# A change to a kernel

A Trainium2 kernel in Tile. Each change is traced through the code before it is run; then its result is given, and at the end why.

## The inputs

From the reference program:

~~~python
D_MODEL = 1024
BATCH = 1
SEQ = 512
DEPTH = 2
HEAD_DIM = 64
A_GROUPS = ((128, 1), (512, 4), (2048, 16))
A_N_GROUPS = 3
A_HEADS_PER_GROUP = 8
A_HEADS = A_N_GROUPS * A_HEADS_PER_GROUP
A_QKV_WIDTH = A_HEADS * HEAD_DIM
A_WIDTH = A_HEADS_PER_GROUP * HEAD_DIM
A_Q_BLOCK = 64
B_Q_HEADS = 8
B_KV_HEADS = 2
B_WIDTH = B_Q_HEADS * HEAD_DIM
B_KV_WIDTH = B_KV_HEADS * HEAD_DIM
B_Q_BLOCK = 128
GRID_W = 64
ROPE_THETA = 10000.0
REL_BUCKETS = 32
REL_MAX_DISTANCE = 1024
LN_EPS = 1e-5
QK_EPS = 1e-6
NEG_INF = -1e30
DEEPNORM_ALPHA = float((2 * DEPTH) ** 0.25)
DEEPNORM_BETA = float((8 * DEPTH) ** -0.25)
SPLITS = (A_QKV_WIDTH, A_QKV_WIDTH, A_QKV_WIDTH, A_WIDTH,
          B_WIDTH, B_KV_WIDTH, B_KV_WIDTH, B_WIDTH, 2 * D_MODEL)
SPLIT_POINTS = tuple(int(v) for v in np.cumsum(SPLITS)[:-1])
IN_WIDTH = int(sum(SPLITS))
kernel_name = "hybrid_dilated_gqa_gated_encoder"
_drawn_inputs = setup_inputs
def setup_inputs(seed: int = 0) -> dict:
    key = jax.random.key(seed)
    ks = jax.random.split(key, 16)
    f32 = jnp.float32
    D = D_MODEL
    x = jax.random.normal(ks[0], (BATCH, SEQ, D), f32)
    c = jax.random.normal(ks[1], (BATCH, D), f32)
    rel_table = 0.2 * jax.random.normal(ks[2], (REL_BUCKETS, A_HEADS), f32)
    ln_g = 1.0 + 0.02 * jax.random.normal(ks[3], (DEPTH, D), f32)
    ln_b = 0.02 * jax.random.normal(ks[4], (DEPTH, D), f32)
    w_ada = jax.random.normal(ks[5], (DEPTH, D, 3 * D), f32) * (D ** -0.5)
    b_ada = 0.02 * jax.random.normal(ks[6], (DEPTH, 3 * D), f32)
    col_scale = np.concatenate([
        np.full((n,), DEEPNORM_BETA if i in (2, 6) else 1.0, np.float32)
        for i, n in enumerate(SPLITS)])
    w_in = jax.random.normal(ks[7], (DEPTH, D, IN_WIDTH), f32) * (D ** -0.5) * jnp.asarray(col_scale)
    b_gate = 0.02 * jax.random.normal(ks[8], (DEPTH, 2 * D), f32)
    q_norm_g = 1.0 + 0.02 * jax.random.normal(ks[9], (DEPTH, HEAD_DIM), f32)
    k_norm_g = 1.0 + 0.02 * jax.random.normal(ks[10], (DEPTH, HEAD_DIM), f32)
    w_pa = jax.random.normal(ks[11], (DEPTH, A_WIDTH, D), f32) * (A_WIDTH ** -0.5) * DEEPNORM_BETA
    w_pb = jax.random.normal(ks[12], (DEPTH, B_WIDTH, D), f32) * (B_WIDTH ** -0.5) * DEEPNORM_BETA
    w_o = jax.random.normal(ks[13], (DEPTH, D, D), f32) * (D ** -0.5) * DEEPNORM_BETA
    return {"x": x, "c": c, "rel_table": rel_table, "ln_g": ln_g, "ln_b": ln_b,
            "w_ada": w_ada, "b_ada": b_ada, "w_in": w_in, "b_gate": b_gate,
            "q_norm_g": q_norm_g, "k_norm_g": k_norm_g, "w_pa": w_pa, "w_pb": w_pb, "w_o": w_o}
def setup_inputs(seed=0):
    import zlib
    import numpy as np
    out = dict(_drawn_inputs(seed))
    spreads = {}
    factors = {'rel_table': 8.0,
     'b_ada': 8.0,
     'b_gate': 64.0,
     'q_norm_g': 64.0,
     'k_norm_g': 64.0,
     'w_pa': 3.082}
    for name, (base, spread) in spreads.items():
        noise = np.random.default_rng([zlib.crc32(name.encode()), seed]).standard_normal(out[name].shape)
        drawn = base * np.exp(spread * noise) if base else spread * noise
        out[name] = __import__('jax').numpy.asarray(drawn.astype(out[name].dtype))
    for name, factor in factors.items():
        out[name] = (out[name] * factor).astype(out[name].dtype)
    return out
~~~

## The kernel

This version passes the check below. Parts that the changes do not touch are left out, as marked.

~~~python
from collections import deque
from contextlib import ExitStack
import numpy as np
import concourse.bass as bass
import concourse.tile as tile
from concourse import mybir
from concourse._compat import with_exitstack
from concourse.masks import make_identity
F32 = mybir.dt.float32
F32R = mybir.dt.float32r
AF = mybir.ActivationFunctionType
OP = mybir.AluOpType
AX = mybir.AxisListType
S, D, DEPTH = 512, 1024, 2
NIN = 8448
AQ, AK, AV, AZ = 0, 1536, 3072, 4608
BQ, BK, BZ, GL = 5120, 5632, 5888, 6400
ALPHA = float((2 * DEPTH) ** 0.25)
NEG = -1e30
NG = 40
RATE = 1.1
WARM = (6, 6)
_STAT = {}
@with_exitstack
def trunk_kernel(ctx, tc, x, c, rel_table, ln_g, ln_b, w_ada, b_ada, w_in, b_gate,
                 q_norm_g, k_norm_g, w_pa, w_pb, w_o, rope, buckets, out):
    nc = tc.nc
    pe, act, dve, pool, sp = nc.tensor, nc.scalar, nc.vector, nc.gpsimd, nc.sync
    def dram(t, off, ap):
        return bass.AP(tensor=t.tensor, offset=t.offset + off, ap=ap)
    one = ctx.enter_context(tc.tile_pool(name="one", bufs=1))
    ring = ctx.enter_context(tc.tile_pool(name="ring", bufs=2))
    psum = ctx.enter_context(tc.tile_pool(name="psum", bufs=1, space=bass.MemoryType.PSUM))
    dsc = ctx.enter_context(tc.tile_pool(name="dsc", bufs=1, space=bass.MemoryType.DRAM))
    ctx.enter_context(tc.manual_schedule())
    MUL, ADD, SUB = OP.mult, OP.add, OP.subtract
    uid = [0]
    def fresh(p):
        uid[0] += 1
        return f"{p}{uid[0]}"
    class Slots:
        def __init__(self, pool_, tag, n, shape):
            self.pool, self.tag, self.shape = pool_, tag, shape
            self.free_ = deque(range(n))
            self.slot = {}
            self.low = n
        def get(self, dt=F32, shape=None):
            i = self.free_.popleft()
            self.low = min(self.low, len(self.free_))
            n = fresh(self.tag)
            t = self.pool.tile(shape or self.shape, dt, tag=f"{self.tag}_{i}", name=n)
            self.slot[id(t)] = (i, t)
            return t
        def put(self, *ts):
            for t in ts:
                i, _ = self.slot.pop(id(t))
                self.free_.append(i)
    G = Slots(one, "g", NG, [128, 512])
    B1 = Slots(psum, "b", 4, [128, 512])
    def big(tag):
        return psum.tile([128, 1024], F32, tag=tag, name=fresh(tag))
    def tmp4(tag="s"):
        return ring.tile([128, 1024], F32, tag=tag, name=fresh(tag))
    def mm(o, l, r, start, stop):
        pe.matmul(o, l, r, start=start, stop=stop, skip_group_check=True)
    class Stream:
        RAW = 5
        def __init__(self):
            self.loads, self.jobs, self.ready = deque(), deque(), deque()
            self.out = 0
            self.raws = {}
        def add(self, key, raws):
            for k, r in enumerate(raws):
                self.loads.append((key, k, r))
        def prefetch(self):
            while self.loads and self.out < self.RAW:
                key, k, aps = self.loads.popleft()
                t = ring.tile([128, 4, 256], F32, tag="raw", bufs=self.RAW, name=fresh("raw"))
                for dst, src in aps:
                    sp.dma_start(t[:, dst[0]:dst[1], dst[2]:dst[3]], src)
                self.raws[key, k] = t
                self.out += 1
        def taken(self, key, k):
            del self.raws[key, k]
            self.out -= 1
    W = Stream()
    def chunk_aps(mat, n, c0):
        def half(k0):
            return [((0, 4, 0, 256), dram(mat, k0 * 128 * n + c0, [[n, 128], [128 * n, 4], [1, 256]]))]
        return half
    def w_chunk(key, mat, n, c0):
        h = chunk_aps(mat, n, c0)
        return key, [h(0), h(4)]
    def ada_piece(l, cols, k0):
        aps = []
        for s, c0 in enumerate(cols):
            aps.append(((0, 4, s * 128, s * 128 + 128),
                        dram(w_ada[l], k0 * 128 * 3 * D + c0, [[3 * D, 128], [128 * 3 * D, 4], [1, 128]])))
        return aps
    ada_cols = {}
    for g in range(8):
        ada_cols[g] = (g * 128, D + g * 128)
    for g in range(4):
        ada_cols[8 + g] = (2 * D + g * 256, 2 * D + g * 256 + 128)
    hi_lo = {}
    def split_piece(key, p):
        if p == 0:
            hi = ring.tile([128, 8, 256], F32R, tag="wh", name=fresh("wh"))
            lo = ring.tile([128, 8, 256], F32R, tag="wl", name=fresh("wl"))
            hi_lo[key] = (hi, lo)
        hi, lo = hi_lo[key]
        raw = W.raws[key, p // 2]
        s, d = slice(2 * (p % 2), 2 * (p % 2) + 2), slice(2 * p, 2 * p + 2)
        act.activation(hi[:, d], raw[:, s], AF.Copy)
        dve.tensor_sub(lo[:, d], raw[:, s], hi[:, d].bitcast(F32))
        if p % 2:
            W.taken(key, p // 2)
    order = []
    for l in range(DEPTH):
        wl = w_in[l]
# ... lines 121 to 133 left out
    seq = [k for ch in order for k, _ in ch]
    seq = seq[3:]
# ... lines 136 to 147 left out
    idn = one.tile([128, 128], F32, name="idn")
    make_identity(nc, idn)
    ones = one.tile([128, 128], F32, name="ones")
    dve.memset(ones, 1.0)
    mhalf = one.tile([128, 1], F32, name="mhalf")
    dve.memset(mhalf, -0.5)
    cols = one.tile([128, 128], F32, name="cols")
    sc = one.tile([128, 8], F32, name="sc")
# ... lines 156 to 158 left out
    aff = one.tile([128, 16], F32, name="aff")
    crow = one.tile([8, 128], F32, name="crow")
    sp.dma_start(crow, dram(c, 0, [[128, 8], [1, 128]]))
    row_src = []
    for l in range(DEPTH):
        row_src += [(8 + 40 * l, 24, b_ada[l]), (32 + 40 * l, 16, b_gate[l])]
    row_src += [(88, 8, ln_g[0]), (96, 8, ln_b[0])]
    def row_load(rows, i):
        at, n, src = row_src[i]
        pool.dma_start(rows[at:at + n, 0:128], dram(src, 0, [[128, n], [1, 128]]))
    def start_constants():
        rows = G.get()
        pool.memset(rows[:, 0:128], 0.0)
        row_load(rows, 0)
        bank = B1.get()
        pe.transpose(bank[:, 0:8], crow, idn[0:8, 0:8])
        act.activation(sc, bank[:, 0:8], AF.Sigmoid)
        dve.tensor_mul(sc, sc, bank[:, 0:8])
        B1.put(bank)
        return rows
    def bias_rows(rows, part):
        s = slice(0, 32) if part == 0 else slice(32, 128)
        bank = B1.get()
        pe.transpose(bank[:, :128], rows[:, 0:128], idn)
        dve.tensor_copy(cols[:, s], bank[:, s])
        B1.put(bank)
        b = bcol[part]
        dve.tensor_scalar(b[:, 8:16], b[:, 8:16], 1.0, None, op0=ADD)
        if part:
            G.put(rows)
    def affine(l):
        dve.tensor_mul(aff[:, 8:16], lncol[0], mod[l][:, 8:16])
        dve.tensor_mul(aff[:, 0:8], lncol[1], mod[l][:, 8:16])
        dve.tensor_add(aff[:, 0:8], aff[:, 0:8], mod[l][:, 0:8])
    mod = [one.tile([128, 16], F32, name=f"mod{l}") for l in range(DEPTH)]
    gate = {}
    accs = {}
    def acc_tile():
        return ring.tile([128, 256], F32, tag="acc", bufs=4, name=fresh("acc"))
    def ada_pool(raw, h):
        a = acc_tile()
        pool.tensor_tensor(out=raw, in0=raw, in1=sc[:, 4 * h:4 * h + 4, None].to_broadcast([128, 4, 256]), op=MUL)
        pool.tensor_tensor(out=raw[:, 0:2], in0=raw[:, 0:2], in1=raw[:, 2:4], op=ADD)
        pool.tensor_tensor(out=a, in0=raw[:, 0], in1=raw[:, 1], op=ADD)
        return a
    def ada_dve(a, raw, h, k, first):
        col = sc[:, 4 * h + k:4 * h + k + 1]
        if first:
            dve.tensor_scalar(a, raw[:, k], col, None, op0=MUL)
        else:
            dve.scalar_tensor_tensor(a, raw[:, k], col, a, op0=MUL, op1=ADD)
    def ada_step(key, h, raw):
        _, l, g = key
        a = ada_pool(raw, h)
        if h == 0:
            accs[key] = a
        else:
            b = accs.pop(key)
            pool.tensor_tensor(out=a, in0=a, in1=b, op=ADD)
            later(2, lambda: ada_sum(l, g, [a]))
    def ada_sum(l, g, a2):
        b = B1.get()
        for i, a in enumerate(a2):
            if g < 8:
                for j in range(2):
                    mm(b[:, j:j + 1], a[:, 128 * j:128 * j + 128], ones[:, 0:1], i == 0 and j == 0, a is a2[-1])
            else:
                mm(b[:, 0:256], ones, a, i == 0, a is a2[-1])
        if g < 8:
            dve.tensor_add(mod[l][:, g::8], b[:, 0:2], bcol[l][:, g::8])
        else:
            gt = gate_tile(l, (g - 8) // 2)
            s = slice(256 * (g % 2), 256 * (g % 2) + 256)
            dve.tensor_add(gt[:, s], b[:, 0:256], gt[:, s])
        B1.put(b)
    def gate_tile(l, hh):
        if (l, hh) not in gate:
            t = one.tile([128, 512], F32, tag=f"gate{hh}", name=fresh("gate"))
            pool.dma_start(t, dram(b_ada[l], 2 * D + 512 * hh, [[0, 128], [1, 512]]))
            gate[l, hh] = t
        return gate[l, hh]
    state = {"i": 0, "p": 0, "t": 0}
    ada_done = set()
    def pump_ada():
        for (key, k) in list(W.raws):
            if key[0] == "ada":
                raw = W.raws[key, k]
                ada_step(key, k, raw)
                W.taken(key, k)
                return
    later_q = []
    def later(n, f):
        later_q.append([state["t"] + n, f])
    def run_later(force=False):
        due = [q for q in later_q if force or q[0] <= state["t"]]
        for q in due:
            later_q.remove(q)
            q[1]()
        return bool(due)
    def tick(n=1):
        state["t"] += 1
        run_later()
        for _ in range(n):
            p = state["p"]
            if state["i"] < len(seq):
                split_piece(seq[state["i"]], p)
                W.prefetch()
            state["p"] = (p + 1) % 4
            if p == 3:
                state["i"] += 1
            if p % 2:
                pump_ada()
                W.prefetch()
    uh = one.tile([128, 8, 512], F32R, name="uh")
    ul = one.tile([128, 8, 512], F32R, name="ul")
    def feature_unit(w, kts, o, nt, src, on_done):
        hi, lo = w
        n = slice(nt * 128, nt * 128 + 128)
        for j, kt in enumerate(kts):
            h_, l_ = src(j)
            mm(o, hi[:, kt, n], h_, j == 0, False)
            mm(o, hi[:, kt, n], l_, False, False)
            mm(o, lo[:, kt, n], h_, False, j == len(kts) - 1)
            if len(kts) == 8 and j == 3:
                yield
        on_done(o)
        yield
    def u_src(j):
        return uh[:, j], ul[:, j]
    def feature_chunk(key, on_done):
        w = hi_lo.pop(key)
        for nt in range(2):
            o = B1.get()
            for _ in feature_unit(w, range(8), o, nt, u_src, lambda o: on_done(nt, o)):
                tick()
                yield
            B1.put(o)
    def token_mms(w, o, toks):
        hi, lo = w
        for kt in range(8):
            mm(o, uh[:, kt, toks], hi[:, kt], kt == 0, False)
            mm(o, uh[:, kt, toks], lo[:, kt], False, False)
            mm(o, ul[:, kt, toks], hi[:, kt], False, kt == 7)
    def token_chunk(key, tok, on_done):
        w = hi_lo.pop(key)
        for rp in range(2):
            o = B1.get()
            for r2 in range(2):
                r = 2 * rp + r2
                token_mms(w, o[:, 256 * r2:256 * r2 + 256], tok(r))
                if r2:
                    on_done(rp, o)
                tick()
                yield
            B1.put(o)
    tvec = dsc.tile([24, 1024], F32, name="tvec")
    tz0 = dsc.tile([8, 128, 384], F32, name="tz0")
    tz12 = dsc.tile([8, 128, 2, 128], F32, name="tz12")
    def build_bias():
        hot = [G.get(), G.get()]
        tb = G.get()
        for h in range(2):
            pool.memset(hot[h], 0.0)
            sp.dma_start(hot[h][0:33], buckets[:, 512 * h:512 * h + 512])
        pool.memset(tb[:, 0:128], 0.0)
        pool.memset(tb[32:33, 0:128], 1.0)
        sp.dma_start(tb[0:32, 0:24], rel_table)
        def rows_():
            for h in range(2):
                p = B1.get()
                mm(p, tb[:, 0:128], hot[h], True, True)
                v = G.get()
                act.activation(v[0:24], p[0:24], AF.Copy)
                B1.put(p)
                sp.dma_start(tvec[:, 512 * h:512 * h + 512], v[0:24])
                G.put(v)
            G.put(tb, *hot)
        def tiles():
            td = tvec[:]
            sp.dma_start(tz0, dram(td, 127, [[1024, 8], [-1, 128], [1, 384]]))
            for g in (1, 2):
                sp.dma_start(tz12[:, :, g - 1],
                             dram(td, 1024 * 8 * g + 256 + 256 * g + 127, [[1024, 8], [-1, 128], [1, 128]]))
        later(8, rows_)
        later(10, tiles)
    def load_bias(st, hf):
        for h in range(4):
            st["b0", hf, h] = G.get()
            pool.dma_start(st["b0", hf, h][:, 0:384], tz0[4 * hf + h])
        for pr in range(2):
            st["b12", hf, pr] = G.get()
            h0 = 4 * hf + 2 * pr
            pool.dma_start(st["b12", hf, pr].rearrange("p (h k) -> p h k", h=2),
                           tz12[h0:h0 + 2].rearrange("h q g k -> q h (g k)"))
    ropec = one.tile([128, 2, 4, 64], F32, name="ropec")
    gtab = [[one.tile([128, 4, 64], F32, name=f"gt{a}{b}") for b in range(2)] for a in range(2)]
    grow = one.tile([128, 2, 2, 64], F32, name="grow")
    def rope_loads(l):
        if l == 0:
            for j in range(2):
                sp.dma_start(ropec[:, j], dram(rope, j * 512 * 64, [[64, 128], [128 * 64, 4], [1, 64]]))
        for a, g in enumerate((q_norm_g, k_norm_g)):
            sp.dma_start(grow[:, a, 0], dram(g[l], 0, [[0, 128], [1, 64]]))
    def rope_tables(l):
        for a in range(2):
            for hh in range(2):
                for s in range(2):
                    o = 32 * hh + 16 * s
                    pool.tensor_copy(grow[:, a, 1, o:o + 16], grow[:, a, 0, 32 * hh + 16 * (1 - s):][:, :16])
            for b in range(2):
                pool.tensor_tensor(out=gtab[a][b], in0=ropec[:, b],
                                   in1=grow[:, a, b:b + 1].to_broadcast([128, 4, 64]), op=MUL)
    small = ring
    def norm_copy(src, nh):
        f = 2 * nh * 64
        xq = G.get()
        act.activation(xq[:, 0:f].rearrange("p (r d) -> p r d", r=2), src, AF.Copy)
        return xq
    def norm_stat(xq, nh):
        ng = 2 * nh
        f = ng * 64
        sq = tmp4("s")
        act.activation(sq[:, 0:f], xq[:, 0:f], AF.Square)
        st = small.tile([128, 4, 8], F32, tag="nst", name=fresh("nst"))
        dve.tensor_reduce(out=st[:, 0, 0:ng], in_=sq[:, 0:f].rearrange("p (g d) -> p g d", d=64), op=ADD, axis=AX.X)
        v, y = st[:, 0, 0:ng], st[:, 1, 0:ng]
        dve.tensor_scalar(v, v, 1.0 / 64, 1e-6, op0=MUL, op1=ADD)
        pool.tensor_tensor(out=y, in0=v, in1=mhalf.to_broadcast([128, ng]), op=OP.pow)
        return st
    def norm_rope(xq, st, nh, r0, a, outs, scale):
        ng = 2 * nh
        f = ng * 64
# ... lines 391 to 406 left out
        for r2 in range(2):
# ... lines 408 to 410 left out
        G.put(xq)
    def newton(v, y, t):
        dve.tensor_mul(t, y, y)
        dve.tensor_mul(t, t, v)
        dve.tensor_scalar(t, t, -0.5, 1.5, op0=MUL, op1=ADD)
        dve.tensor_mul(y, y, t)
    def b_copy_kv(rp, o, st):
        if "v" not in st:
            st["v"] = G.get()
        st["xk", rp] = norm_copy(o[:, :, 0:128], 2)
        act.activation(st["v"].rearrange("p (r d) -> p r d", r=4)[:, 2 * rp:2 * rp + 2], o[:, :, 128:256], AF.Copy)
    def b_copy_q(ch, rp, o, st):
        st["xq", ch, rp] = norm_copy(o, 4)
    def b_prepare(st):
        items = [("k", 0, 0), ("k", 0, 1), ("q", 0, 0), ("q", 1, 0), ("q", 0, 1), ("q", 1, 1)]
        stat = {}
        def A(i):
            kind, ch, rp = items[i]
            stat[i] = norm_stat(st["xk", rp] if kind == "k" else st["xq", ch, rp], 2 if kind == "k" else 4)
        def C(i):
            kind, ch, rp = items[i]
            if kind == "k":
                kd = st["kd", rp] = G.get()
                kdv = kd.rearrange("p (r h e d) -> p r h e d", r=2, h=2, e=2)
                norm_rope(st.pop(("xk", rp)), stat.pop(i), 2, 2 * rp, 1, lambda r2: kdv[:, r2], 1.0)
            else:
                qs = [G.get(), G.get()]
                norm_rope(st.pop(("xq", ch, rp)), stat.pop(i), 4, 2 * rp, 0,
                          lambda r2: qs[r2].rearrange("p (h e d) -> p h e d", h=4, e=2), 0.125)
                for r2 in range(2):
                    st["qd", ch, 2 * rp + r2] = qs[r2]
# ... lines 442 to 456 left out
    def b_keys(st):
        for kv in range(2):
            o = B1.get()
            for r in range(4):
                k = st["kd", r // 2].rearrange("p (r h f) -> p r h f", r=2, h=2)[:, r % 2, kv]
                pe.transpose(o[:, 128 * r:128 * r + 128], k, idn)
            ks = G.get(F32R)
            act.activation(ks, o, AF.Copy)
            dve.tensor_tensor(out=ks[64:128], in0=o[64:128], in1=ks[64:128].bitcast(F32), op=SUB)
            B1.put(o)
            st["ks", kv] = ks
        G.put(st["kd", 0], st["kd", 1])
    def mixer_b(st, ys):
        subs = [(r, hp) for r in range(4) for hp in range(4)]
        def Q(i):
# ... lines 472 to 476 left out
            q = small.tile([128, 2, 256], F32R, tag="qst", name=fresh("qst"))
# ... lines 478 to 483 left out
        def L(i):
# ... lines 485 to 490 left out
            sm = small.tile([128, 3, 2], F32, tag="bst", name=fresh("bst"))
# ... lines 492 to 500 left out
        def T(i):
            st["pt", i] = transpose_p(st.pop(("p", i)))
        def V(i):
            r, hp = subs[i]
            pt = st.pop(("pt", i)).rearrange("p (e k q) -> p e k q", e=2, k=4)
            v = st["v"].rearrange("p (r h d) -> p r h d", r=4, h=2)
            o = B1.get()
            for k in range(4):
                for e in range(2):
                    mm(o[64 * e:64 * e + 64, 0:128], v[:, k, hp // 2], pt[:, e, k], k == 0, k == 3)
            dve.tensor_copy(ys[hp][:, 128 * r:128 * r + 128], o[:, 0:128])
            B1.put(o)
        yield from pipeline(len(subs), Q, L, T, V, lambda i: True, st["more"])
    def transpose_p(p):
        t = big("T")
        for j in range(8):
            pe.transpose(t[:, 128 * j:128 * j + 128], p[:, 128 * j:128 * j + 128], idn)
        pt = tmp4("pt")
        act.activation(pt, t, AF.Copy)
        return pt
# ... lines 521 to 544 left out
    fscr = [dsc.tile([512, 8], F32, name=f"fscr{h}") for h in range(2)]
    frow = [dsc.tile([32, 128], F32, name=f"frow{h}") for h in range(2)]
    def mixer_a(st, hf, ys, more=()):
        n12, n0 = ("st12", hf), ("st0", hf)
        st[n12] = small.tile([128, 4, 4, 2], F32, tag="st12", name=fresh("st12"))
        st[n0] = small.tile([128, 4, 4, 2], F32, tag="st0", name=fresh("st0"))
        subs = [(k, pr, pp) for k in (1, 0) for pr in range(2) for pp in range(2)]
        def L(i):
# ... lines 553 to 571 left out
            sm = small.tile([128, 2, 2], F32, tag="ast", name=fresh("ast"))
# ... lines 573 to 592 left out
        def T(i):
            st["pt", i] = transpose_p(st.pop(("p", i)))
# ... lines 595 to 633 left out
        def need(i):
            k, pr, pp = subs[i]
            return all(("k", g, hf, pr) in st for g in ((1, 2) if k else (0,)))
# ... lines 637 to 642 left out
        s0 = small.tile([128, 4, 4, 2], F32, tag="st0p", name=fresh("st0p"))
        pool.dma_start(s0.rearrange("p r h s -> p (r h s)"), fscr[hf].rearrange("(i r) x -> i (r x)", r=4))
        s12 = st[n12]
        ft = small.tile([128, 6, 16], F32, tag="ft", name=fresh("ft"))
        fb = {}
        def factors():
            v = [ft[:, j].rearrange("p (h r) -> p r h", h=4) for j in range(6)]
            dve.tensor_tensor(out=v[4], in0=s0[:, :, :, 0], in1=s12[:, :, :, 0], op=OP.min)
            dve.tensor_sub(v[0], v[4], s0[:, :, :, 0])
            dve.tensor_sub(v[1], v[4], s12[:, :, :, 0])
            act.activation(ft[:, 0:2], ft[:, 0:2], AF.Exp)
            dve.tensor_mul(v[2], v[0], s0[:, :, :, 1])
            dve.tensor_mul(v[3], v[1], s12[:, :, :, 1])
            dve.tensor_add(ft[:, 2], ft[:, 2], ft[:, 3])
            dve.reciprocal(ft[:, 3], ft[:, 2])
            dve.tensor_tensor(out=ft[:, 0:2], in0=ft[:, 0:2], in1=ft[:, 3:4].to_broadcast([128, 2, 16]), op=MUL)
        def spread():
            b = B1.get()
            pe.transpose(b[0:32, 0:128], ft[:, 0:2].rearrange("p f x -> p (f x)"), idn)
            fr = small.tile([32, 128], F32, tag="fr", name=fresh("fr"))
# ... lines 663 to 689 left out
    def weave(main, fill, rate):
# ... lines 691 to 703 left out
        for f in fill:
            if f == "block":
                assert run_later(True)
    def evac_qk(st, kind, g, hf, scale):
        def f(nt, o):
            t = G.get()
            if g:
                act.activation(t.rearrange("p (r i) -> p r i", r=4), o.rearrange("p (i r) -> p r i", r=4),
                               AF.Copy, scale=scale)
            else:
                act.activation(t, o, AF.Copy, scale=scale)
            st[kind, g, hf, nt] = t
        return f
    def evac_v(st, g, hf):
        def f(rp, o):
            t = G.get()
            act.activation(t, o, AF.Copy)
            st["vt", g, hf, rp] = t
            st["v", g, hf, rp] = t.rearrange("p (r d) -> p r d", r=2)
        return f
    def shift_v(st, hf):
        tiles = [G.get(), G.get()]
        for j, t in enumerate(tiles):
            st["vst", hf, j] = t
            st["vs", hf, j] = t.rearrange("p (r d) -> p r d", r=2)
        for s in range(3):
            d = st["vs", hf, s // 2][:, s % 2]
            sp.dma_start(d[0:64], st["v", 0, hf, s // 2][64:128, s % 2])
            sp.dma_start(d[64:128], st["v", 0, hf, (s + 1) // 2][0:64, (s + 1) % 2])
    def half_chunks(l, st, hf):
        for g in (1, 2, 0):
            tok = (lambda r: slice(r, 512, 4)) if g else (lambda r: slice(128 * r, 128 * r + 128))
            yield from token_chunk((l, f"v{g}{hf}"), tok, evac_v(st, g, hf))
            if g == 0:
                shift_v(st, hf)
            yield from feature_chunk((l, f"q{g}{hf}"), evac_qk(st, "q", g, hf, 0.125))
            yield from feature_chunk((l, f"k{g}{hf}"), evac_qk(st, "k", g, hf, 1.0))
    def z_chunks(l, zs):
        for n in ("bz0", "bz1", "az0", "az1"):
            def f(nt, o):
                t = G.get()
                act.activation(t, o, AF.Copy)
                zs[n[:2], 2 * int(n[2]) + nt] = t
            yield from feature_chunk((l, n), f)
    xs = dsc.tile([512, 1024], F32, name="xs")
    def make_u(r, xt, h, u):
        b = B1.get()
        for k in range(4):
            pe.transpose(b[:, 128 * k:128 * k + 128], xt[h][:, 128 * k:128 * k + 128], idn)
        for k in range(4):
            kt = 4 * h + k
            o, i = u[:, 128 * kt:128 * kt + 128], b[:, 128 * k:128 * k + 128]
            if k % 2:
                act.activation(o, i, AF.Identity, bias=aff[:, kt:kt + 1], scale=aff[:, 8 + kt:9 + kt])
            else:
                dve.tensor_scalar(o, i, aff[:, 8 + kt:9 + kt], aff[:, kt:kt + 1], op0=MUL, op1=ADD)
        B1.put(b)
    def split_u(r, u):
        uv = u.rearrange("p (k t) -> p k t", k=8)
        ts = slice(128 * r, 128 * r + 128)
        act.activation(uh[:, :, ts], uv, AF.Copy)
        dve.tensor_sub(ul[:, :, ts], uv, uh[:, :, ts].bitcast(F32))
    def first_chunks(l, st):
        big_o = {"bkv": big("L"), "bq0": big("T")}
        def unit(n, r):
            token_mms(hi_lo[l, n], big_o[n][:, 256 * r:256 * r + 256], slice(128 * r, 128 * r + 128))
            if r % 2:
                o = big_o[n].rearrange("p (r n) -> p r n", r=4)[:, r - 1:r + 1]
                if n == "bkv":
                    b_copy_kv(r // 2, o, st)
                else:
                    b_copy_q(0, r // 2, o, st)
        for r in range(3):
            unit("bkv", r)
            tick(2 if r < 2 else 0)
        for r in range(3):
            unit("bq0", r)
            tick(0)
        unit("bkv", 3)
        tick(2)
        unit("bq0", 3)
        tick(2)
        hi_lo.pop((l, "bkv"))
        hi_lo.pop((l, "bq0"))
        for _ in token_chunk((l, "bq1"), lambda r: slice(128 * r, 128 * r + 128),
                             lambda rp, o: b_copy_q(1, rp, o.rearrange("p (r n) -> p r n", r=2), st)):
            pass
    def warm(o, n):
        for _ in range(n):
            mm(o[:, 0:128], idn, ones, True, True)
    def start_layer0(st):
        bk, bq = big("L"), big("T")
        b1 = [B1.get(), B1.get()]
        raws, xts, wsl, us, sums, parts = {}, {}, {}, {}, {}, {}
        pair = []
        def load(kt):
            if kt > 7:
                return
            for h in range(2):
                raw = ring.tile([128, 4, 256], F32, tag="raw", bufs=Stream.RAW, name=fresh("raw"))
# ... lines 804 to 806 left out
            x_t = G.get()
            sp.dma_start(x_t.rearrange("p (r d) -> p r d", r=4),
                         dram(x, kt * 128, [[D, 128], [128 * D, 4], [1, 128]]))
            xts[kt] = x_t
            w = tmp4("s" if kt % 2 else "pt")
            sp.dma_start(w[:, 0:768], dram(w_in[0], kt * 128 * NIN + BQ, [[NIN, 128], [1, 768]]))
            wsl[kt] = w
        def ada0(kt):
            sums[kt] = [ada_pool(raws.pop((kt, 0)), 0)]
        def ada1(kt, ks):
            if kt == 0 and 0 in ks:
                sums[kt].append(acc_tile())
            for k in ks:
                ada_dve(sums[kt][-1], raws[kt, 1], 1, k, kt == 0 and k == 0)
            if 3 in ks:
                del raws[kt, 1]
        def wsplit(kt):
            w = wsl.pop(kt)
            if kt % 2 == 0:
                pair.append([ring.tile([128, 2048], F32R, tag=t, name=fresh(t)) for t in ("wh", "wl")])
            o = 1024 * (kt % 2)
            hi, lo = (t[:, o:o + 768] for t in pair[-1])
            act.activation(hi, w[:, 0:768], AF.Copy)
            dve.tensor_sub(lo, w[:, 0:768], hi.bitcast(F32))
            parts[kt] = hi, lo
        def modulate(kt):
            xt = xts.pop(kt)
            b = B1.get()
            for r in range(4):
                pe.transpose(b[:, 128 * r:128 * r + 128], xt[:, 128 * r:128 * r + 128], idn)
            G.put(xt)
            ada_sum(0, kt, sums.pop(kt))
            u = us[kt] = G.get()
            act.activation(u, b, AF.Identity, bias=mod[0][:, kt:kt + 1], scale=mod[0][:, 8 + kt:9 + kt])
            B1.put(b)
            act.activation(uh[:, kt], u, AF.Copy)
        def low(kt):
            u = us.pop(kt)
            dve.tensor_sub(ul[:, kt], u, uh[:, kt].bitcast(F32))
            G.put(u)
        def products(kt, rs):
            hi, lo = parts[kt]
            for r in rs:
                ts = slice(128 * r, 128 * r + 128)
                dst = [bq[:, 256 * r:256 * r + 256], b1[r // 2][:, 256 * (r % 2):256 * (r % 2) + 256],
                       bk[:, 256 * r:256 * r + 256]]
                for j, (a, w_) in enumerate(((uh, hi), (uh, lo), (ul, hi))):
                    for n in range(3):
                        mm(dst[n], a[:, kt, ts], w_[:, 256 * n:256 * n + 256],
                           kt == 0 and j == 0 and r % 2 == 0, kt == 7 and j == 2)
        load(0)
        rows = start_constants()
# ... lines 859 to 867 left out
        for kt in range(8):
# ... lines 869 to 890 left out
        for rp in range(2):
            b_copy_kv(rp, bk.rearrange("p (r n) -> p r n", r=4)[:, 2 * rp:2 * rp + 2], st)
        for rp in range(2):
            b_copy_q(0, rp, bq.rearrange("p (r n) -> p r n", r=4)[:, 2 * rp:2 * rp + 2], st)
        for rp in range(2):
# ... lines 896 to 898 left out
    def silu_gate(ys, zs, kind, n, outs):
# ... lines 900 to 910 left out
        outs[n] = (h_, l_)
    def merge_chunks(l, ya, yb, b_done, zs, merged, preload):
        outs = {"az": {}, "bz": {}}
        todo = deque([(k, n) for k in ("bz", "az") for n in range(4)])
        def advance():
            if todo:
                k, n = todo[0]
                ys = ya if k == "az" else yb
                if n in ys and (k == "az" or "b" in b_done):
                    todo.popleft()
                    silu_gate(ys, zs, k, n, outs[k])
                    return True
            return False
        for j in range(4):
            sg = {}
            def gate_evac(br):
                def f(nt, o):
                    t = G.get()
                    act.activation(t, o, AF.Sigmoid, bias=gcol[l][:, 8 * br + 2 * j + nt:8 * br + 2 * j + nt + 1])
                    sg[br, nt] = t
                return f
# ... lines 932 to 944 left out
                    def f(o):
                        dve.tensor_mul(sg[br, nt], sg[br, nt], o)
# ... lines 947 to 960 left out
    def out_proj(l, merged, xt, done):
        def unit(j, r):
            hi, lo = hi_lo[l, f"wo{j}"]
            o = B1.get()
            ts = slice(128 * r, 128 * r + 128)
            ov = o[:, 0:256]
            for kt in range(8):
                h_, l_ = merged[kt]
                mm(ov, h_[:, ts], hi[:, kt], kt == 0, False)
                mm(ov, h_[:, ts], lo[:, kt], False, False)
                mm(ov, l_[:, ts], hi[:, kt], False, kt == 7)
            cs = slice(256 * (j % 2), 256 * (j % 2) + 256)
            t = small.tile([128, 256], F32, tag="wot", name=fresh("wot"))
            dve.tensor_mul(t, ov, gate[l, j // 2][:, cs])
            xv = xt[r][j // 2][:, cs]
            dve.scalar_tensor_tensor(xv, xv, ALPHA, t, op0=MUL, op1=ADD)
            B1.put(o)
        plan = [(0, r, 1) for r in range(4)] + [(1, r, 1) for r in range(4)]
        plan += [(2, 0, 2), (2, 1, 2), (3, 0, 0), (2, 2, 0), (3, 1, 0), (2, 3, 2), (3, 2, 1), (3, 3, 1)]
        for j, r, n in plan:
            unit(j, r)
            tick(n)
            if j == 3:
                done(r)
        for j in range(4):
            hi_lo.pop((l, f"wo{j}"))
    def layer_norm(l, r, xt, gb):
        st = small.tile([128, 2, 6], F32, tag="bn", name=fresh("bn"))
        for h in range(2):
            dve.bn_stats(st[:, h], xt[h])
        mv = small.tile([128, 6], F32, tag="mv", name=fresh("mv"))
        dve.bn_aggr(mv[:, 0:2], st.rearrange("p a b -> p (a b)"))
        dve.tensor_scalar(mv[:, 2:3], mv[:, 1:2], eps, None, op0=ADD)
        pool.tensor_tensor(out=mv[:, 3:4], in0=mv[:, 2:3], in1=mhalf, op=OP.pow)
        newton(mv[:, 2:3], mv[:, 3:4], mv[:, 4:5])
        dve.scalar_tensor_tensor(mv[:, 5:6], mv[:, 0:1], -1.0, mv[:, 3:4], op0=MUL, op1=MUL)
        last = l == DEPTH - 1
        for h in range(2):
            act.activation(xt[h], xt[h], AF.Identity, scale=mv[:, 3:4], bias=mv[:, 5:6])
            if last:
                dve.tensor_mul(xt[h], xt[h], gb[0][h])
                dve.tensor_add(xt[h], xt[h], gb[1][h])
                sp.dma_start(dram(out, r * 128 * D + 512 * h, [[D, 128], [1, 512]]), xt[h])
        if last:
            return
        u = tmp4("s")
        def keep(h):
            pool.tensor_tensor(out=xt[h], in0=xt[h], in1=gb[0][h], op=MUL)
            pool.tensor_tensor(out=xt[h], in0=xt[h], in1=gb[1][h], op=ADD)
            pool.dma_start(xs[128 * r:128 * r + 128, 512 * h:512 * h + 512], xt[h])
        def tr(h):
            make_u(r, xt, h, u)
            keep(h)
            if h:
                split_u(r, u)
        later(3, lambda: tr(0))
        later(3, lambda: tr(1))
    nxt = None
    for l in range(DEPTH):
        st = {"more": deque()}
        if l == 0:
            start_layer0(st)
            build_bias()
        else:
            first_chunks(l, st)
            for t in nxt.values():
                G.put(*t)
            G.put(*gb[0], *gb[1])
        yb = {n: G.get() for n in range(4)}
        ya, zs, merged, b_done = {}, {}, {}, {}
        src = x[0] if l == 0 else xs
        xt = {}
        def preload(n):
            for r in range(len(xt), min(len(xt) + n, 4)):
                xt[r] = [G.get(), G.get()]
                for h in range(2):
                    sp.dma_start(xt[r][h], src[128 * r:128 * r + 128, 512 * h:512 * h + 512])
        def main():
            yield from b_prepare(st)
            yield from mixer_b(st, yb)
            b_done["b"] = True
            G.put(st["v"], st["ks", 0], st["ks", 1])
            yield from mixer_a(st, 0, ya, deque([lambda: None] * 4 + [lambda: load_bias(st, 1)]))
            yield from mixer_a(st, 1, ya)
        def fill():
            yield from half_chunks(l, st, 0)
            yield from half_chunks(l, st, 1)
            yield from z_chunks(l, zs)
            yield from merge_chunks(l, ya, yb, b_done, zs, merged, preload)
        weave(main(), fill(), RATE)
        if l + 1 < DEPTH:
            rope_loads(l + 1)
            later(2, lambda: rope_tables(l + 1))
        preload(4)
        gb = [[G.get(), G.get()] for _ in range(2)]
        for g, t in zip((ln_g, ln_b), gb):
            for h in range(2):
                sp.dma_start(t[h], dram(g[l], 512 * h, [[0, 128], [1, 512]]))
        if l + 1 < DEPTH:
            affine(l + 1)
        out_proj(l, merged, xt, lambda r: layer_norm(l, r, xt[r], gb))
        for t in merged.values():
            G.put(*t)
        if l + 1 < DEPTH:
            for hh in range(2):
                gate_tile(l + 1, hh)
        nxt = xt
    _STAT["low"] = (G.low, B1.low)
_INS = ['x', 'c', 'rel_table', 'ln_g', 'ln_b', 'w_ada', 'b_ada', 'w_in', 'b_gate',
        'q_norm_g', 'k_norm_g', 'w_pa', 'w_pb', 'w_o', 'rope', 'buckets']
_OUTS = [((1, 512, 1024), 'float32')]
# ... lines 1072 to 1078 left out
    def bucket(rel):
        a = np.abs(rel)
        af = np.maximum(a, 1).astype(np.float32)
        large = 8 + (np.log(af / np.float32(8)) / np.float32(np.log(128.0)) * np.float32(8)).astype(np.int32)
        return np.where(rel > 0, 16, 0) + np.where(a < 8, a, np.minimum(large, 15))
# ... lines 1084 to 1091 left out
def kernel(**inputs):
# ... lines 1093 to 1097 left out
    for name in _INS:
        a = np.ascontiguousarray(inputs[name])
        arrays[f"in_{name}_dram"] = a
        args.append(nc.dram_tensor(f"in_{name}_dram", a.shape, mybir.dt.from_np(a.dtype), kind="ExternalInput").ap())
    for i, (shape, dtype) in enumerate(_OUTS):
        dt = mybir.dt.from_np(np.dtype(dtype))
        args.append(nc.dram_tensor(f"out_{i}_dram", shape, dt, kind="ExternalOutput").ap())
# ... lines 1105 to 1109 left out
~~~

## The check

Each version is built for the chip and then run in the instruction-level simulator with its race detector on. The run must end, and the outputs must be finite and agree with the reference within bounds. A version can fail by a data race, a semaphore race, a deadlock, NaN or inf, wrong values, a read of memory that it has not written, or a refusal by the build. The simulator fills memory that was never written with NaN and refuses most reads of bytes that still belong to an earlier tile. Tile gives a tile its slot at its first write; tiles of one tag take their slots in the order in which the code first writes them, while other ready work may be reordered; a deadlock over slots is found when the kernel is built. The race detector takes semaphore waits and drains, with what follows from them, as order. Queue order serves between TensorE's matmuls and transposes, except in the row-tile case below; on another engine it does not order a compute instruction's write after an earlier compute instruction's read, whatever the distance. It also counts as data races, when nothing orders them, two engines on one PSUM bank and 32-partition quadrant, reads included; two matmuls from different row tiles of one tiling mode into one bank and quadrant; and two Pool instructions in which different Q7 cores both read or both write the same 16 partitions, the cores being counted from each operand's start partition. A wait on an engine's compute instruction covers its earlier compute instructions. Most reads of SBUF or PSUM bytes last written under another tensor's name are refused, padding included.

## Change 1, to the kernel above

~~~diff
--- before.py
+++ after.py
@@ -20,6 +20,10 @@
 NG = 40
 RATE = 1.1
 WARM = (6, 6)
+APART = (1, 2)
+PIECES = (1, 1, 1, 1, 2, 2, 2, 2, 1, 1, 1, 1, 0, 0, 1, 1)
+FIRST = (1, 1, 1, 1)
+LN = (3, 4)
 _STAT = {}
 @with_exitstack
 def trunk_kernel(ctx, tc, x, c, rel_table, ln_g, ln_b, w_ada, b_ada, w_in, b_gate,
@@ -103,10 +107,26 @@
     for g in range(4):
         ada_cols[8 + g] = (2 * D + g * 256, 2 * D + g * 256 + 128)
     hi_lo = {}
+    class Held:
+        def __init__(self):
+            self.tiles = [G.get(F32R, [128, 2, 256]) for _ in range(4)]
+        def __getitem__(self, ix):
+            k = ix[1]
+            if isinstance(k, slice):
+                return self.tiles[k.start // 2][:]
+            return self.tiles[k // 2][(ix[0], k % 2) + ix[2:]]
+    in_slots = {(l, "wo3") for l in range(DEPTH)} | {(l, "bq1") for l in range(1, DEPTH)}
+    def drop(key):
+        for w in hi_lo.pop(key):
+            if isinstance(w, Held):
+                G.put(*w.tiles)
     def split_piece(key, p):
         if p == 0:
-            hi = ring.tile([128, 8, 256], F32R, tag="wh", name=fresh("wh"))
-            lo = ring.tile([128, 8, 256], F32R, tag="wl", name=fresh("wl"))
+            if key in in_slots:
+                hi, lo = Held(), Held()
+            else:
+                hi = ring.tile([128, 8, 256], F32R, tag="wh", name=fresh("wh"))
+                lo = ring.tile([128, 8, 256], F32R, tag="wl", name=fresh("wl"))
             hi_lo[key] = (hi, lo)
         hi, lo = hi_lo[key]
         raw = W.raws[key, p // 2]
@@ -165,7 +185,7 @@
     row_src += [(88, 8, ln_g[0]), (96, 8, ln_b[0])]
     def row_load(rows, i):
         at, n, src = row_src[i]
-        pool.dma_start(rows[at:at + n, 0:128], dram(src, 0, [[128, n], [1, 128]]))
+        sp.dma_start(rows[at:at + n, 0:128], dram(src, 0, [[128, n], [1, 128]]))
     def start_constants():
         rows = G.get()
         pool.memset(rows[:, 0:128], 0.0)
@@ -190,6 +210,17 @@
         dve.tensor_mul(aff[:, 8:16], lncol[0], mod[l][:, 8:16])
         dve.tensor_mul(aff[:, 0:8], lncol[1], mod[l][:, 8:16])
         dve.tensor_add(aff[:, 0:8], aff[:, 0:8], mod[l][:, 0:8])
+    arow = dsc.tile([16, 128], F32, name="arow")
+    def affine_rows(l):
+        affine(l)
+        def f():
+            b = B1.get()
+            pe.transpose(b[0:16, 0:128], aff, idn)
+            t = small.tile([16, 128], F32, tag="fr", name=fresh("fr"))
+            dve.tensor_copy(t, b[0:16, 0:128])
+            B1.put(b)
+            sp.dma_start(arow, t)
+        later(1, f)
     mod = [one.tile([128, 16], F32, name=f"mod{l}") for l in range(DEPTH)]
     gate = {}
     accs = {}
@@ -215,7 +246,7 @@
         else:
             b = accs.pop(key)
             pool.tensor_tensor(out=a, in0=a, in1=b, op=ADD)
-            later(2, lambda: ada_sum(l, g, [a]))
+            later(4, lambda: ada_sum(l, g, [a]))
     def ada_sum(l, g, a2):
         b = B1.get()
         for i, a in enumerate(a2):
@@ -234,7 +265,7 @@
     def gate_tile(l, hh):
         if (l, hh) not in gate:
             t = one.tile([128, 512], F32, tag=f"gate{hh}", name=fresh("gate"))
-            pool.dma_start(t, dram(b_ada[l], 2 * D + 512 * hh, [[0, 128], [1, 512]]))
+            sp.dma_start(t, dram(b_ada[l], 2 * D + 512 * hh, [[0, 128], [1, 512]]))
             gate[l, hh] = t
         return gate[l, hh]
     state = {"i": 0, "p": 0, "t": 0}
@@ -300,7 +331,7 @@
             mm(o, uh[:, kt, toks], lo[:, kt], False, False)
             mm(o, ul[:, kt, toks], hi[:, kt], False, kt == 7)
     def token_chunk(key, tok, on_done):
-        w = hi_lo.pop(key)
+        w = hi_lo[key]
         for rp in range(2):
             o = B1.get()
             for r2 in range(2):
@@ -308,6 +339,8 @@
                 token_mms(w, o[:, 256 * r2:256 * r2 + 256], tok(r))
                 if r2:
                     on_done(rp, o)
+                if rp and r2:
+                    drop(key)
                 tick()
                 yield
             B1.put(o)
@@ -746,24 +779,16 @@
                 zs[n[:2], 2 * int(n[2]) + nt] = t
             yield from feature_chunk((l, n), f)
     xs = dsc.tile([512, 1024], F32, name="xs")
-    def make_u(r, xt, h, u):
+    def make_u(r, h, u):
         b = B1.get()
         for k in range(4):
-            pe.transpose(b[:, 128 * k:128 * k + 128], xt[h][:, 128 * k:128 * k + 128], idn)
-        for k in range(4):
-            kt = 4 * h + k
-            o, i = u[:, 128 * kt:128 * kt + 128], b[:, 128 * k:128 * k + 128]
-            if k % 2:
-                act.activation(o, i, AF.Identity, bias=aff[:, kt:kt + 1], scale=aff[:, 8 + kt:9 + kt])
-            else:
-                dve.tensor_scalar(o, i, aff[:, 8 + kt:9 + kt], aff[:, kt:kt + 1], op0=MUL, op1=ADD)
+            pe.transpose(b[:, 128 * k:128 * k + 128], u[:, 512 * h + 128 * k:512 * h + 128 * k + 128], idn)
+        bv = b.rearrange("p (k t) -> p k t", k=4)
+        ks, ts = slice(4 * h, 4 * h + 4), slice(128 * r, 128 * r + 128)
+        act.activation(uh[:, ks, ts], bv, AF.Copy)
+        dve.tensor_sub(ul[:, ks, ts], bv, uh[:, ks, ts].bitcast(F32))
         B1.put(b)
-    def split_u(r, u):
-        uv = u.rearrange("p (k t) -> p k t", k=8)
-        ts = slice(128 * r, 128 * r + 128)
-        act.activation(uh[:, :, ts], uv, AF.Copy)
-        dve.tensor_sub(ul[:, :, ts], uv, uh[:, :, ts].bitcast(F32))
-    def first_chunks(l, st):
+    def first_chunks(l, st, keep):
         big_o = {"bkv": big("L"), "bq0": big("T")}
         def unit(n, r):
             token_mms(hi_lo[l, n], big_o[n][:, 256 * r:256 * r + 256], slice(128 * r, 128 * r + 128))
@@ -773,21 +798,16 @@
                     b_copy_kv(r // 2, o, st)
                 else:
                     b_copy_q(0, r // 2, o, st)
-        for r in range(3):
-            unit("bkv", r)
-            tick(2 if r < 2 else 0)
-        for r in range(3):
-            unit("bq0", r)
-            tick(0)
-        unit("bkv", 3)
-        tick(2)
-        unit("bq0", 3)
-        tick(2)
-        hi_lo.pop((l, "bkv"))
-        hi_lo.pop((l, "bq0"))
+        for r in range(4):
+            for n in ("bkv", "bq0"):
+                unit(n, r)
+                keep()
+                tick(FIRST[r])
+        drop((l, "bkv"))
+        drop((l, "bq0"))
         for _ in token_chunk((l, "bq1"), lambda r: slice(128 * r, 128 * r + 128),
                              lambda rp, o: b_copy_q(1, rp, o.rearrange("p (r n) -> p r n", r=2), st)):
-            pass
+            keep()
     def warm(o, n):
         for _ in range(n):
             mm(o[:, 0:128], idn, ones, True, True)
@@ -812,12 +832,19 @@
             sp.dma_start(w[:, 0:768], dram(w_in[0], kt * 128 * NIN + BQ, [[NIN, 128], [1, 768]]))
             wsl[kt] = w
         def ada0(kt):
-            sums[kt] = [ada_pool(raws.pop((kt, 0)), 0)]
+            if kt == 0:
+                sums[0] = [acc_tile()]
+                for k in range(4):
+                    ada_dve(sums[0][0], raws[0, 0], 0, k, k == 0)
+                del raws[0, 0]
+            else:
+                sums[kt] = [ada_pool(raws.pop((kt, 0)), 0)]
         def ada1(kt, ks):
-            if kt == 0 and 0 in ks:
+            apart = kt in APART
+            if apart and 0 in ks:
                 sums[kt].append(acc_tile())
             for k in ks:
-                ada_dve(sums[kt][-1], raws[kt, 1], 1, k, kt == 0 and k == 0)
+                ada_dve(sums[kt][-1], raws[kt, 1], 1, k, apart and k == 0)
             if 3 in ks:
                 del raws[kt, 1]
         def wsplit(kt):
@@ -975,57 +1002,82 @@
             xv = xt[r][j // 2][:, cs]
             dve.scalar_tensor_tensor(xv, xv, ALPHA, t, op0=MUL, op1=ADD)
             B1.put(o)
-        plan = [(0, r, 1) for r in range(4)] + [(1, r, 1) for r in range(4)]
-        plan += [(2, 0, 2), (2, 1, 2), (3, 0, 0), (2, 2, 0), (3, 1, 0), (2, 3, 2), (3, 2, 1), (3, 3, 1)]
-        for j, r, n in plan:
+            if j == 0:
+                bn[r] = small.tile([128, 4, 6], F32, tag="bn", bufs=4, name=fresh("bn"))
+            dve.bn_stats(bn[r][:, j], xv)
+        bn = {}
+        plan = [(0, r) for r in range(4)] + [(1, r) for r in range(4)] + [(j, r) for r in range(4) for j in (2, 3)]
+        for (j, r), n in zip(plan, PIECES):
             unit(j, r)
+            if j == 3:
+                done(r, bn[r])
             tick(n)
-            if j == 3:
-                done(r)
         for j in range(4):
-            hi_lo.pop((l, f"wo{j}"))
-    def layer_norm(l, r, xt, gb):
-        st = small.tile([128, 2, 6], F32, tag="bn", name=fresh("bn"))
-        for h in range(2):
-            dve.bn_stats(st[:, h], xt[h])
-        mv = small.tile([128, 6], F32, tag="mv", name=fresh("mv"))
-        dve.bn_aggr(mv[:, 0:2], st.rearrange("p a b -> p (a b)"))
+            drop((l, f"wo{j}"))
+    def layer_norm(l, r, xt, rows, bn):
+        mv = small.tile([128, 6], F32, tag="mv", bufs=4, name=fresh("mv"))
+        dve.bn_aggr(mv[:, 0:2], bn.rearrange("p a b -> p (a b)"))
         dve.tensor_scalar(mv[:, 2:3], mv[:, 1:2], eps, None, op0=ADD)
         pool.tensor_tensor(out=mv[:, 3:4], in0=mv[:, 2:3], in1=mhalf, op=OP.pow)
-        newton(mv[:, 2:3], mv[:, 3:4], mv[:, 4:5])
-        dve.scalar_tensor_tensor(mv[:, 5:6], mv[:, 0:1], -1.0, mv[:, 3:4], op0=MUL, op1=MUL)
         last = l == DEPTH - 1
-        for h in range(2):
-            act.activation(xt[h], xt[h], AF.Identity, scale=mv[:, 3:4], bias=mv[:, 5:6])
-            if last:
-                dve.tensor_mul(xt[h], xt[h], gb[0][h])
-                dve.tensor_add(xt[h], xt[h], gb[1][h])
+        u = None if last else tmp4("s")
+        def normalise():
+            newton(mv[:, 2:3], mv[:, 3:4], mv[:, 4:5])
+            dve.scalar_tensor_tensor(mv[:, 5:6], mv[:, 0:1], -1.0, mv[:, 3:4], op0=MUL, op1=MUL)
+            for h in range(2):
+                act.activation(xt[h], xt[h], AF.Identity, scale=mv[:, 3:4], bias=mv[:, 5:6])
+                if not last:
+                    uv = u[:, 512 * h:512 * h + 512]
+                    pool.tensor_tensor(out=uv, in0=xt[h], in1=rows[0][h], op=MUL)
+                    pool.tensor_tensor(out=uv, in0=uv, in1=rows[1][h], op=ADD)
+        def finish():
+            for h in range(2):
+                dve.tensor_mul(xt[h], xt[h], rows[0][h])
+                dve.tensor_add(xt[h], xt[h], rows[1][h])
                 sp.dma_start(dram(out, r * 128 * D + 512 * h, [[D, 128], [1, 512]]), xt[h])
-        if last:
-            return
-        u = tmp4("s")
-        def keep(h):
-            pool.tensor_tensor(out=xt[h], in0=xt[h], in1=gb[0][h], op=MUL)
-            pool.tensor_tensor(out=xt[h], in0=xt[h], in1=gb[1][h], op=ADD)
-            pool.dma_start(xs[128 * r:128 * r + 128, 512 * h:512 * h + 512], xt[h])
-        def tr(h):
-            make_u(r, xt, h, u)
-            keep(h)
-            if h:
-                split_u(r, u)
-        later(3, lambda: tr(0))
-        later(3, lambda: tr(1))
+        at_once = r == 3
+        if at_once:
+            normalise()
+        else:
+            later(1, normalise)
+        if not last:
+            later(LN[0] - at_once, lambda: make_u(r, 0, u))
+            later(LN[1] - at_once, lambda: make_u(r, 1, u))
+        elif at_once:
+            run_later(True)
+            finish()
+        else:
+            later(2, finish)
+    def row_tiles(src, offs):
+        ts = [[G.get() for _ in range(2)] for _ in offs]
+        for o, t in zip(offs, ts):
+            for h in range(2):
+                sp.dma_start(t[h], dram(src, o + 512 * h, [[0, 128], [1, 512]]))
+        return ts
     nxt = None
+    late_put = []
     for l in range(DEPTH):
         st = {"more": deque()}
         if l == 0:
             start_layer0(st)
             build_bias()
         else:
-            first_chunks(l, st)
-            for t in nxt.values():
+            gb = row_tiles(ln_g[l - 1], [0]) + row_tiles(ln_b[l - 1], [0])
+            todo = deque([(r, h) for r in range(4) for h in range(2)])
+            def keep():
+                if todo:
+                    r, h = todo.popleft()
+                    t = nxt[r][h]
+                    pool.tensor_tensor(out=t, in0=t, in1=gb[0][h], op=MUL)
+                    pool.tensor_tensor(out=t, in0=t, in1=gb[1][h], op=ADD)
+                    sp.dma_start(xs[128 * r:128 * r + 128, 512 * h:512 * h + 512], t)
+                    G.put(t)
+            first_chunks(l, st, keep)
+            while todo:
+                keep()
+            G.put(*gb[0], *gb[1])
+            for t in late_put.pop():
                 G.put(*t)
-            G.put(*gb[0], *gb[1])
         yb = {n: G.get() for n in range(4)}
         ya, zs, merged, b_done = {}, {}, {}, {}
         src = x[0] if l == 0 else xs
@@ -1051,19 +1103,20 @@
         if l + 1 < DEPTH:
             rope_loads(l + 1)
             later(2, lambda: rope_tables(l + 1))
+            later(1, lambda: affine_rows(l + 1))
         preload(4)
-        gb = [[G.get(), G.get()] for _ in range(2)]
-        for g, t in zip((ln_g, ln_b), gb):
-            for h in range(2):
-                sp.dma_start(t[h], dram(g[l], 512 * h, [[0, 128], [1, 512]]))
         if l + 1 < DEPTH:
-            affine(l + 1)
-        out_proj(l, merged, xt, lambda r: layer_norm(l, r, xt[r], gb))
+            rows = []
+            later(3, lambda: rows.extend(row_tiles(arow[:], [D, 0])))
+        else:
+            rows = row_tiles(ln_g[l], [0]) + row_tiles(ln_b[l], [0])
+        out_proj(l, merged, xt, lambda r, bn: layer_norm(l, r, xt[r], rows, bn))
         for t in merged.values():
             G.put(*t)
         if l + 1 < DEPTH:
             for hh in range(2):
                 gate_tile(l + 1, hh)
+            late_put.append(rows)
         nxt = xt
     _STAT["low"] = (G.low, B1.low)
 _INS = ['x', 'c', 'rel_table', 'ln_g', 'ln_b', 'w_ada', 'b_ada', 'w_in', 'b_gate',
~~~

### Trace

1. The hunks in order.
 - New constants: `APART`, `PIECES`, `FIRST`, `LN`.
 - `Held` keeps a split weight in four G slots per half, for both `wo3` keys and layer 1's `bq1`. `drop` releases them.
 - `row_load` and `gate_tile` move to the SP queue.
 - `affine_rows` transposes `aff` into DRAM `arow` [16,128], using ring tag `fr`.
 - The delay of `ada_sum` goes from 2 to 4 ticks (`acc`, 4 buffers).
 - `token_chunk` drops its weight after its last unit.
 - `make_u` transposes from `u` and writes `uh` and `ul` directly. `split_u` goes.
 - `first_chunks` interleaves `bkv` and `bq0`, with `tick(FIRST[r])`.
 - `ada0` and `ada1` regroup the accumulators in `start_layer0`.
 - `out_proj` gets a new plan, `PIECES`, and per-block `bn` (4 buffers).
 - `layer_norm` is deferred. `row_tiles`, `late_put` and `keep` are new.

2. `Held` indexing. `hi[:, d]` with d = 2p..2p+2 gives `self.tiles[p][:]`, [128,2,256], the shape of `raw[:, s]`. `hi[:, kt, n]` gives `tiles[kt // 2][:, kt % 2, n]`, and `hi[:, kt]` likewise. A slot is 512 fp32 and the tile is 2 x 256. `drop` returns the very objects that `get` recorded, so `self.slot.pop(id(t))` finds them. This closes.

3. Does G run out? In `out_proj`: merged 16, `xt` 8, rows 4, `wo3` 8, which makes 36 of `NG = 40`. In layer 1's `first_chunks`: `nxt` 8, rows 4, gb 4, `bq1` 8, copies up to 6, which makes 30. No overrun shows in the printed holdings.

4. `arow`. Registered at tick T: `affine_rows` runs at T+1, `f` at T+2, `row_tiles` at T+3. `aff[:, 0:8]` (shift) lands in rows 0-7 and `aff[:, 8:16]` (scale) in rows 8-15, at element 8*128 = 1024 = D. `row_tiles(arow[:], [D, 0])` therefore gives scale, then shift, as `normalise` uses them (`MUL` by `rows[0]`, `ADD` `rows[1]`). The whole `fr` tile of 16 rows is written before its DMA reads it. The first `normalise` runs at T+10, after `rows` is filled. This closes.

5. `acc` with delay 4. `tick` runs `run_later()` before the pieces, and at most one `pump_ada` runs in a tick where n is at most 2. At the fastest, a key's second tile is made at t1, and the fourth tile after it at t1+4. There `ada_sum` is issued first, in the same tick. The order is right.

6. `ada0(0)` now starts its accumulator on DVE with `first` true at k = 0. `ada1(0, …)` adds onto it because 0 is not in `APART`. For kt 1 and 2 a second accumulator is started with `first`. `ada_sum` handles lists of two. The interleaving inside `start_layer0` is left out, so the slot timing there is not judged.

7. The `s` ring for `u` (2 buffers). `done(0)` comes at T+9, `normalise` at T+10, and `make_u` at T+12 and T+13. `u` of r = 2 is first written at T+14, after `make_u(0, 1, u)`. For r = 3, `normalise` is at once at T+15, and `make_u(1, 1, u)` ran in the tick that reached T+15. Block 3's `make_u` runs at T+17 and T+18, before any unit with r = 3 in `first_chunks`. Token blocks of `uh` and `ul` are ready in time.

8. Next, the weight pieces. Where does the split stream stand when `out_proj` starts? Call d the number of pieces of `wo1` already done. The weave is partly left out, but the passing code fixes d. It ticked one piece after each of the first eight units, then 2, 2, 0, 0, 0, 2, 1, 1. `wh` and `wl` have 2 slots, so `wo2` takes `wo0`'s slot, `wo3` takes `wo1`'s, and `bkv` takes `wo2`'s.
 - With d = 0: `wo1` in ticks 0-3, `wo2` in 4-7, `wo3` in 8-9, then nothing until `bkv` starts after unit (2,3). `bq0` gets its four pieces in the first two `tick(2)` of `first_chunks`. Everything fits.
 - With d = 1: the second `tick(2)`, after (2,1), would first write `bkv` into `wo2`'s slot, before units (2,2) and (2,3) that still read it, so that write would have to wait for them. A larger d moves that write earlier still.

 So d = 0 is likely. The diff does not alter the tick calls before `out_proj`: `token_chunk` still ticks once per unit.

9. `PIECES` by hand with d = 0.
 - Units 0-3, one each: `wo1`.
 - Units 4-5, two each: `wo2` in ring slot 0, after `wo0`'s last unit (index 3).
 - Units 6-7, two each: `wo3` into G slots.
 - Units 8-11, one each: `bkv` in ring slot 1, after `wo1`'s last unit (index 7).
 - Units 12-13: none.
 - Unit 14, after (2,3): `bq0` p = 0, taking ring slot 0 from `wo2`.
 - Unit 15: `bq0` p = 1.

 The sum is 18: sixteen for four keys, and two for `bq0`. No tick stands between `out_proj` and `first_chunks`.

10. `first_chunks` with `FIRST = (1, 1, 1, 1)`. The loop is `for r` outside, `for n in ("bkv", "bq0")` inside. Unit (`bkv`, 0) runs with a complete weight. `tick(1)` then writes `bq0` p = 2, that is kt 4 and 5. Then comes unit (`bq0`, 0). `token_mms(hi_lo[l, n], …)` loops `for kt in range(8)` and reads `hi[:, 6]`, `hi[:, 7]`, `lo[:, 6]` and `lo[:, 7]`. Those belong to p = 3, `d = slice(6, 8)`, which is only written by the next `tick`, after this unit.

11. Could those bytes be written elsewhere? `bq0` of layer 1 is not in `in_slots`, so it is a ring tile, and only `split_piece` writes it. Ring slot 0's part for kt 6 and 7 was last written as `wo2`. `hi_lo` already has the key since p = 0, so no KeyError stops the trace. The matmul is issued ahead of the piece, and Tile's dependency follows code order, so it does not wait for that later write. The read meets bytes of an earlier tile. This follows to a failure.

12. The rest of that loop: ticks 3-6 make `bq1` in G slots, tick 7 starts the next key in `bkv`'s slot, after unit (`bkv`, 3), and tick 8 goes on. Those placements are legal. Only the first `bq0` unit comes one piece too early.

13. `keep` multiplies and adds on Pool, stores to `xs` and returns the slot. All eight halves go before `preload` reads `xs`. `bn[r][:, j]` is complete for j = 0..3 before `done`, and `bn` and `mv` have four buffers for four blocks. Nothing further shows.

14. Weighing. The early read of layer 1's `bq0` kt 6 and 7 does not depend on the schedule, since it is fixed by code order and piece counts. The delay-4 `acc` ring is ordered. The forecast is a refused read of memory that still holds `wo2`'s data.

Verdict before the run: it reads memory that it has not written, or goes out of bounds (chance of passing: 6 in 100).

### Result

The version read memory that it had not written, or went out of bounds.

~~~text
RuntimeError: Attempt to read data for sbuf tensor wh856_5891 (id: 637) accessed memory that's potentially conflicting with
  - wh808_5477 (line 128, id: 603)
~~~

## Trying a fix

Step 10 found this fault and step 11 the conflict: `wh856_5891` is layer 1's `bq0`, and `wh808_5477` (line 128) is `wo2` in the same ring slot. `bq0` p = 3 must precede unit (`bq0`, 0), without a net gain of stream pieces before the next chunk.

~~~diff
--- before.py
+++ after.py
@@ -23,5 +23,5 @@
 APART = (1, 2)
 PIECES = (1, 1, 1, 1, 2, 2, 2, 2, 1, 1, 1, 1, 0, 0, 1, 1)
-FIRST = (1, 1, 1, 1)
+FIRST = (2, 1, 0, 0)
 LN = (3, 4)
 _STAT = {}
~~~

The first tick writes both missing `bq0` pieces; the next three write all of `bq1`. Steps 9 and 12 miss that 18 + 8 + 4 pieces exceed the passing 16 + 8 + 4, which likely puts a third key into `v10`'s slot before its last unit. Six pieces here restore 28. Pumps stay at most one per tick there, so `acc` remains ordered. The left-out order and deferred reads are the remaining risk. Chance of passing: 80 in 100.

The patched version passed the check.

The run confirms that two pieces after unit (`bkv`, 0) remove the refused read; no chip ran it. It cures the fault, and gives up two pieces of stream lead over change 1. "without a net gain of stream pieces" is no requirement shown: the need to keep to 28 pieces, and the fear for `v10`'s slot, rest on a guess at the left-out order, and no run tested the trailing zeros alone. The zero for r = 2 has a reason in the printed code: a piece there would start the key after `bq1` in `bkv`'s slot before unit (`bkv`, 3). To end `PIECES` in 2, 1 and keep `FIRST` at ones would do the same at tick 6 of `first_chunks`.

## Why change 1 failed

The rule, from the check's statement, is that most reads of bytes still belonging to an earlier tile are refused. A matmul's read must therefore follow, in code order, the write of every byte that it takes. Before the change two `tick(2)` calls, with the pieces split in `out_proj`, came before any `bq0` unit.

A chip would be harmed: the code issues the matmul first, so it multiplies by `wo2`'s weights (not run).

The trace in hindsight. Steps 8 to 11 decided it.

Step 3 is false: "copies up to 6" should be 7 (two `xk`, four `xq`, one `v`), so its sum is 31, still under 40.

Step 8 inferred d = 0 through the partly left-out `weave`; it stays likely. Step 6 left the slot timing in `start_layer0` open; the failing version reached the simulator, so the build found no deadlock over slots there, and its lines there also stand in the patched version, which ran clean. That also speaks against the block that the forecast feared from the 30 pieces of the failing version.

To carry over. When a change reorders units against a piecewise weight split, add up the pieces issued before each consumer and check that all four precede the first unit that loops over all eight kt.
